# A change to a kernel

A Trainium2 kernel in raw Bass. Each change is traced through the code before it is run; then its result is given, and at the end why.

## The inputs

From the reference program:

~~~python
D_MODEL = 1024
BATCH = 1
SEQ = 1024
DEPTH = 1
HEAD_DIM = 64
MIX_WIDTH = D_MODEL
A_WIDTH = D_MODEL // 4
A_HEADS = A_WIDTH // HEAD_DIM
A_DK = HEAD_DIM
A_DV = HEAD_DIM
B_WIDTH = D_MODEL // 2
B_BLOCKS = B_WIDTH // HEAD_DIM
B_CONV = 4
LRU_C = 8.0
C_WIDTH = MIX_WIDTH - A_WIDTH - B_WIDTH
C_HEADS = C_WIDTH // HEAD_DIM
C_DV = HEAD_DIM
C_DK = C_DV // 2
C_GATE_RANK = 16
C_GATE_NORM = 16.0
CHUNK = 64
D_FF = 2688
FFN_CONV = 3
EPS = 1e-6
F_FLOOR = 1e-20
IN_SIZES = (A_HEADS * A_DK, A_HEADS * A_DK, A_HEADS * A_DV, A_HEADS * A_DV,
            B_WIDTH, B_WIDTH,
            C_HEADS * C_DK, C_HEADS * C_DK, C_WIDTH, C_WIDTH, C_GATE_RANK)
IN_SPLITS = tuple(int(s) for s in np.cumsum(IN_SIZES)[:-1])
IN_COLS = int(sum(IN_SIZES))
DEPTH_2 = 2
D_MIX = D_MODEL
DIFF_HEADS = D_MIX // 256
DIFF_QK_DIM = HEAD_DIM
DIFF_V_DIM = 2 * HEAD_DIM
DSA_HEADS = D_MIX // 256
DSA_DIM = HEAD_DIM
IDX_HEADS = D_MIX // 128
IDX_DIM = HEAD_DIM
FOX_HEADS = D_MIX // 256
def setup_inputs(seed=0):
    out = dict(first_inputs(seed))
    for name, value in second_inputs(seed + 1).items():
        if name != "x":
            out[name + "_2"] = value
    return out
def setup_inputs(seed=0):
    import zlib
    import numpy as np
    out = dict(_drawn_inputs(seed))
    spreads = {}
    factors = {'hgrn_norm': 3.836,
     'rg_b_a': 6.26,
     'rg_b_x': 4.231,
     'gla_b_gate': 4.09,
     'gla_norm': 3.833,
     'b_f_2': 64.0,
     'lam_q1_2': 4.803,
     'lam_k1_2': 7.592,
     'lam_q2_2': 3.426,
     'lam_k2_2': 3.443,
     'g_subln_2': 22.646}
    for name, (base, spread) in spreads.items():
        noise = np.random.default_rng([zlib.crc32(name.encode()), seed]).standard_normal(out[name].shape)
        drawn = base * np.exp(spread * noise) if base else spread * noise
        out[name] = jnp.asarray(drawn.astype(out[name].dtype))
    for name, factor in factors.items():
        out[name] = (out[name] * factor).astype(out[name].dtype)
    return out
~~~

## The kernel

This version passes the check below. Parts that the changes do not touch are left out, as marked.

~~~python
import math
from contextlib import ExitStack
import numpy as np
import concourse.bass as bass
from concourse import mybir
FP32 = mybir.dt.float32
BF16 = mybir.dt.bfloat16
INT32 = mybir.dt.int32
ACT = mybir.ActivationFunctionType
ALU = mybir.AluOpType
AX = mybir.AxisListType
P = 128
S = 1024
D = 1024
NT = S // P
KT = D // P
HALF = 512
# ... lines 18 to 29 left out
BISECTIONS = 32
QK_SCALE = 64 ** -0.5
LEVELS = [64, 32, 16, 8, 4, 2, 1]
# ... lines 33 to 44 stand in the diff
    def put(name, value):
        at, width = CONST_AT[name]
        c[:, at:at + width] = value
    put("ident", np.eye(P))
    j = np.arange(P)
    swap = np.zeros((P, P))
# ... lines 51 to 53 left out
    level = np.zeros((P, 7, 64))
    for n, b in enumerate(LEVELS):
        i = np.arange(64)
        block = i // b
        level[:, n, :] = (j[:, None] // (2 * b) == block[None, :]) & (j[:, None] % (2 * b) < b)
    put("level", level.reshape(P, -1))
    keep = np.ones(S)
    keep[::P] = 0.0
    put("keep", keep[None, :])
    pick = np.zeros((P, 4, P))
# ... lines 64 to 66 left out
    inv = (np.float32(10000.0) ** (-np.arange(0, 64, 2, dtype=np.float32) / np.float32(64))).astype(np.float32)
    angle = (np.arange(S, dtype=np.float32)[:, None] * inv[None, :]).astype(np.float32)
    cos, sin = np.cos(angle).T, np.sin(angle).T
# ... lines 70 to 72 left out
class Kit:
    def __init__(self, nc, ctx):
        self.nc, self.ctx = nc, ctx
        self.psum = ctx.enter_context(nc.psum_tensor("psum", [P, 8, HALF], FP32))
        self.sems, self.sem_ctx = [], ctx.enter_context(ExitStack())
    def sem(self, name):
        s = self.sem_ctx.enter_context(self.nc.semaphore(name))
        self.sems.append(s)
        return s
# ... lines 82 to 84 left out
            def _(sp):
                for sem in self.sems:
                    sp.sem_clear(sem)
        self.sem_ctx.close()
        self.sems = []
    def pair(self, n):
        return self.psum[:, 2 * n:2 * n + 2, :].rearrange("p b n -> p (b n)")
class Own:
    def __init__(self, eng, sem):
        self.eng, self.sem, self.n = eng, sem, 0
# ... lines 95 to 98 left out
    def wait(self, n=None):
# ... lines 100 to 103 left out
def sbuf(nc, stack, name, shape, dtype=FP32):
    return stack.enter_context(nc.sbuf_tensor(name, shape, dtype))[(slice(None),) * len(shape)]
def bcast(row_ap):
    return row_ap.partition_broadcast(P)
def norm_stage(kit, tag, X, XT, ident, gain, bias=None, eps=EPS, keep=False):
    nc = kit.nc
    layer = bias is not None
    gain_in, squares, stats, root, rows, turned, copied, dve_own = (
        kit.sem(f"{tag}_{n}") for n in ("gain_in", "squares", "stats", "root", "rows", "turned", "copied",
                                        "dve_own"))
    with ExitStack() as mem:
        G = sbuf(nc, mem, f"{tag}_G", [P, D])
        B = sbuf(nc, mem, f"{tag}_B", [P, D]) if layer else None
        H = None if keep else sbuf(nc, mem, f"{tag}_H", [P, 2, D])
# ... lines 118 to 123 left out
        inv = sbuf(nc, mem, f"{tag}_inv", [P, NT])
        with nc.Block() as block:
            @block.sync
            def _(sp):
                sp.dma_start(G[:, :], bcast(gain)).then_inc(gain_in, 16)
                if layer:
                    sp.dma_start(B[:, :], bcast(bias)).then_inc(gain_in, 16)
# ... lines 131 to 147 left out
            def _(dve):
# ... lines 149 to 159 left out
                for t in range(NT):
# ... lines 161 to 163 left out
                    if layer:
# ... lines 165 to 167 left out
                        dve.tensor_tensor(out, out, B[:, :], ALU.add).then_inc(rows, 1)
                    else:
                        dve.scalar_tensor_tensor(out, X[:, t, :], inv[:, t:t + 1], G[:, :],
                                                 ALU.mult, ALU.mult).then_inc(rows, 1)
            @block.tensor
            def _(pe):
                for t in range(NT):
                    src = X[:, t, :] if keep else H[:, t % 2, :]
                    pe.wait_ge(rows, t + 1)
                    if t >= 2:
                        pe.wait_ge(copied, t - 1)
                    for k in range(KT):
                        last = pe.transpose(kit.pair(t % 2)[:, k * P:(k + 1) * P],
                                            src[:, k * P:(k + 1) * P], ident)
                    last.then_inc(turned, 1)
# ... lines 183 to 189 stand in the diff
    products, taken_act, taken_dve, act_own, dve_own, scaled, swapped = (
        kit.sem(f"{tag}_{n}") for n in ("products", "taken_act", "taken_dve", "act_own", "dve_own",
                                        "scaled", "swapped"))
    last_use = {}
    for u, unit in enumerate(units):
        for i in unit.items:
            last_use[i] = u
    by_act = [u for u, unit in enumerate(units) if unit.by == "act"]
    by_dve = [u for u, unit in enumerate(units) if unit.by != "act"]
    ropes = [u for u, unit in enumerate(units) if unit.by == "rope"]
    with ExitStack() as mem:
# ... lines 201 to 207 stand in the diff
                    eng.wait_ge(taken_act, by_act.index(u) + 1)
                elif units[u].by == "rope":
                    eng.wait_ge(scaled, ropes.index(u) + 1)
                else:
                    eng.wait_ge(taken_dve, [v for v in by_dve if units[v].by == "dve"].index(u) + 1)
            @block.sync
            def _(sp):
# ... lines 215 to 221 stand in the diff
                    pe.wait_ge(scaled, n + 1)
                    if n >= 1:
                        pe.wait_ge(taken_dve, n)
                    for c in range(2):
                        last = pe.matmul(kit.pair(3)[:, c * HALF:(c + 1) * HALF], swap,
                                         rot[:, n % 2, c * HALF:(c + 1) * HALF], start=True, stop=True)
                    last.then_inc(swapped, 1)
                for u, unit in enumerate(units):
                    for i in unit.items:
                        pe.wait_ge(w_in[i % slots], 16 * (i // slots + 1))
# ... lines 232 to 234 left out
                    if unit.kind == "feature":
                        m = unit.width
                        w = W[:, unit.items[0] % slots, 0:KT * m].rearrange("p (k m) -> p k m", k=KT)
                        for c in range(2):
                            for k in range(KT):
                                last = pe.matmul(out[0:m, c * HALF:(c + 1) * HALF], w[:, k, :],
# ... lines 241 to 251 stand in the diff
                        swap_halves(ropes.index(u - 1))
                if len(units) - 1 in ropes:
                    swap_halves(len(ropes) - 1)
            @block.scalar
            def _(act):
                own = Own(act, act_own)
                for u in by_act:
                    act.wait_ge(products, u + 1)
                    units[u].take(act, kit.pair(u % n_pairs), own).then_inc(taken_act, 1)
            @block.vector
# ... lines 262 to 276 stand in the diff
                        dve.scalar_tensor_tensor(rot[:, n % 2, :], out, scale, sin, ALU.mult,
                                                 ALU.mult).then_inc(scaled, 1)
# ... lines 279 to 285 stand in the diff
                        units[u].take(dve, out, own).then_inc(taken_dve, 1)
                if pending:
                    add_partner(*pending.pop())
def copy_into(dst, rows=P, scale=1.0):
    width = dst.free_size()
    return lambda act, psum, own: act.activation(dst, psum[0:rows, 0:width], ACT.Copy, scale=scale)
def copy_into_dve(dst):
    width = dst.free_size()
    return lambda dve, psum, own: dve.tensor_copy(dst, psum[:, 0:width])
def rglru_stage(kit, BX, BG, XT, spare, d):
    nc = kit.nc
    NB = 4
    params, blocks, zeroed, ready, conv, gates, sig, decay, root, gelu, own_d, own_a, done = (
        kit.sem(f"lru_{n}") for n in ("params", "blocks", "zeroed", "ready", "conv", "gates", "sig", "decay",
                                      "root", "gelu", "own_d", "own_a", "done"))
    with ExitStack() as mem:
# ... lines 302 to 304 left out
        A = BX[:, :, 3:3 + S]
        W = spare.rearrange("p (n j m) -> p n j m", n=2, j=NB)
        par = sbuf(nc, mem, "lru_par", [P, 8, NB])
        tmp = sbuf(nc, mem, "lru_tmp", [P, 6, NB])
        with nc.Block() as block:
            @block.sync
            def _(sp):
                with nc.allow_non_contiguous_dma(reason="a few hundred per-channel parameters"):
                    for n, src in enumerate([d["rg_conv_w"][k] for k in range(4)]
                                            + [d["rg_conv_b"], d["rg_b_a"], d["rg_b_x"], d["rg_lambda"]]):
                        sp.dma_start(par[:, n, :], src.rearrange("(j p) -> p j", p=P)).then_inc(params, 16)
                sp.wait_ge(zeroed, 1)
                for n, src in enumerate((d["rg_w_a"], d["rg_w_x"])):
                    for half in range(2):
                        sp.dma_start(W[half * 64:half * 64 + 64, n, :, half * 64:half * 64 + 64],
                                     src.rearrange("(j two) i o -> two i j o", two=2)[half]
                                     ).then_inc(blocks, 16)
            @block.gpsimd
            def _(pool):
                pool.memset(W[:, :, :, :], 0.0).then_inc(zeroed, 1)
# ... lines 325 to 374 left out
            def _(pe):
                pe.wait_ge(blocks, 16 * 4)
                for j in range(NB):
                    pe.wait_ge(conv, j + 1)
                    for n in range(2):
                        if j >= 2:
                            pe.wait_ge(sig, 2 * (j - 2) + n + 1)
                        for c in range(2):
                            last = pe.matmul(kit.pair(2 * n + j % 2)[:, c * HALF:(c + 1) * HALF],
                                             W[:, n, j, :], XC[:, j, c * HALF:(c + 1) * HALF],
                                             start=True, stop=True)
                        last.then_inc(gates, 1)
# ... lines 387 to 411 left out
def gate_prep_stage(kit, AF, AK, CLR, LF, spare, d):
# ... lines 413 to 415 left out
    with ExitStack() as mem:
        par = sbuf(nc, mem, "gp_par", [P, 3])
        lb = sbuf(nc, mem, "gp_lb", [P, 4])
        UP = sbuf(nc, mem, "gp_UP", [16, P])
# ... lines 420 to 422 left out
            def _(sp):
                with nc.allow_non_contiguous_dma(reason="a few hundred per-channel parameters"):
                    sp.dma_start(par[:, 0:2], d["hgrn_lower_bounds"].rearrange("(j p) -> p j", p=P)
                                 ).then_inc(params, 16)
                    sp.dma_start(par[:, 2:3], d["gla_b_gate"].rearrange("(j p) -> p j", p=P)
                                 ).then_inc(params, 16)
                sp.dma_start(UP[:, :], d["gla_w_gate_up"]).then_inc(params, 16)
            @block.tensor
            def _(pe):
                pe.wait_ge(params, 48)
                for c in range(2):
                    last = pe.matmul(kit.pair(0)[:, c * HALF:(c + 1) * HALF], UP[:, :],
                                     CLR[:, c * HALF:(c + 1) * HALF], start=True, stop=True)
                last.then_inc(low, 1)
# ... lines 437 to 475 left out
def gla_stage(kit, Q, K, LF, VA, VC, O, XT, spare, ident, level, keep):
    nc = kit.nc
    NL = len(LEVELS)
# ... lines 479 to 484 left out
    tiles = [(0, 64, 0), (1, 64, 0), (2, 32, 0)]
    units = []
    for g, dk, _ in tiles:
        for u in range(P // dk // 2):
            units.append((g, dk, u))
    with ExitStack() as mem:
        QK = XT[:, 0:NL, :]
        C = XT[:, NL, :]
        Z = spare
        QE = sbuf(nc, mem, "gla_QE", [P, S])
        KL = sbuf(nc, mem, "gla_KL", [P, S])
        EL = sbuf(nc, mem, "gla_EL", [P, NT])
        KLT = sbuf(nc, mem, "gla_KLT", [P, S])
        SC = sbuf(nc, mem, "gla_SC", [P, 2, 2, P])
# ... lines 499 to 674 left out
def head_norm_stage(kit, tag, O, parts, heads, width, gains, eps, copies, ident, scale=None, silu=True):
    nc = kit.nc
    gain_in, sq, root, gated, sums, rows, turned, copied, own_d = (
        kit.sem(f"{tag}_{n}") for n in ("gain_in", "sq", "root", "gated", "sums", "rows", "turned", "copied",
                                        "own_d"))
    W = heads * width
    with ExitStack() as mem:
        G = sbuf(nc, mem, f"{tag}_G", [P, W])
        SQ = sbuf(nc, mem, f"{tag}_SQ", [P, 2, W])
# ... lines 684 to 687 left out
            def _(sp):
                at = 0
                for g, n in gains:
                    sp.dma_start(G[:, at:at + n], bcast(g)).then_inc(gain_in, 16)
                    at += n
# ... lines 693 to 734 left out
            def _(pe):
                for t in range(NT):
                    pe.wait_ge(rows, t + 1)
                    if t >= 2:
                        pe.wait_ge(copied, t - 1)
                    for n, (c, _) in enumerate(copies):
                        last = pe.transpose(kit.pair(t % 2)[:, n * P:(n + 1) * P],
                                            O[:, t, c * P:(c + 1) * P], ident)
                    last.then_inc(turned, 1)
def residual_stage(kit, tag, tiles, w_view, X, alpha, chunk):
    nc = kit.nc
    K = len(tiles)
    n_chunks = D // chunk
    w_in = [kit.sem(f"{tag}_w_in{s}") for s in range(2)]
    products, added = kit.sem(f"{tag}_products"), kit.sem(f"{tag}_added")
    with ExitStack() as mem:
        W = sbuf(nc, mem, f"{tag}_W", [P, 2, K, chunk])
        with nc.Block() as block:
            @block.sync
            def _(sp):
                for c in range(n_chunks):
                    if c >= 2:
                        sp.wait_ge(products, NT * (c - 1))
                    sp.dma_start(W[:, c % 2, :, :], w_view[:, :, c * chunk:(c + 1) * chunk]
                                 ).then_inc(w_in[c % 2], 16)
            @block.tensor
            def _(pe):
                for c in range(n_chunks):
                    pe.wait_ge(w_in[c % 2], 16 * (c // 2 + 1))
                    for t in range(NT):
                        n = c * NT + t
                        if n >= 8:
                            pe.wait_ge(added, n - 7)
                        for k in range(K):
                            last = pe.matmul(kit.psum[:, n % 8, 0:chunk], tiles[k][:, t * P:(t + 1) * P],
                                             W[:, c % 2, k, :], start=k == 0, stop=k == K - 1)
                        last.then_inc(products, 1)
            @block.vector
            def _(dve):
                for n in range(n_chunks * NT):
                    c, t = divmod(n, NT)
                    dve.wait_ge(products, n + 1)
                    x = X[:, t, c * chunk:(c + 1) * chunk]
                    dve.scalar_tensor_tensor(x, x, alpha, kit.psum[:, n % 8, 0:chunk], ALU.mult, ALU.add
                                             ).then_inc(added, 1)
def ffn_stage(kit, XT, PROD, d):
    nc = kit.nc
    SLOTS = 3
    w_in = [kit.sem(f"ffn_w_in{s}") for s in range(2 * SLOTS)]
    params, padded, products, gate_out, conv, gelu, prod, own_d = (
        kit.sem(f"ffn_{n}") for n in ("params", "padded", "products", "gate_out", "conv", "gelu", "prod", "own_d"))
    with ExitStack() as mem:
        W = sbuf(nc, mem, "ffn_W", [P, SLOTS, 2, KT * P])
# ... lines 788 to 790 left out
        with nc.Block() as block:
            @block.sync
            def _(sp):
                with nc.allow_non_contiguous_dma(reason="per-channel parameters"):
                    for n in range(4):
                        src = d["ffn_conv_w"][n] if n < 3 else d["ffn_conv_b"]
                        sp.dma_start(par[:, n, :], src.rearrange("(f p) -> p f", p=P)).then_inc(params, 16)
                for s in range(SLOTS):
                    for n, w in enumerate(("ffn_w_gate", "ffn_w_val")):
                        sp.dma_start(W[:, s, n, :], d[w][s]).then_inc(w_in[2 * s + n], 16)
                with sp.Fori(1, FT // SLOTS) as i:
                    for s in range(SLOTS):
                        for n, w in enumerate(("ffn_w_gate", "ffn_w_val")):
                            sp.wait_ge(products, 2 * (SLOTS * i + s - SLOTS) + n + 1)
                            sp.dma_start(W[:, s, n, :], d[w][SLOTS * i + s]).then_inc(w_in[2 * s + n], 16)
# ... lines 806 to 866 left out
            def _(dve):
# ... lines 868 to 870 left out
                for f in range(FT):
# ... lines 872 to 880 left out
                    dve.scalar_tensor_tensor(Y[:, s, :], g[:, 1:1 + S], par[:, 1, f:f + 1], Y[:, s, :],
                                             ALU.mult, ALU.add).then_inc(conv, 1)
                    if f >= 1:
                        finish(dve, f - 1)
                finish(dve, FT - 1)
# ... lines 886 to 891 stand in the diff
        BG = sbuf(nc, mix, "BG", [P, 4, S])
        gla = ExitStack()
        VA = sbuf(nc, gla, "VA", [P, NT, 512])
        VC = sbuf(nc, gla, "VC", [P, NT, 512])
        Q = sbuf(nc, gla, "Q", [P, 3, S])
        K = sbuf(nc, gla, "K", [P, 3, S])
# ... lines 898 to 900 left out
        BX = sbuf(nc, lru, "BX", [P, 4, 3 + S])
        dst = ([Q[:, 0, :], Q[:, 1, :], AF[:, 0, :], AF[:, 1, :]] + [BX[:, j, 3:3 + S] for j in range(4)]
               + [BG[:, j, :] for j in range(4)] + [Q[:, 2, :], K[:, 2, :]])
        items = [(d["w_in_feat"][m], S) for m in range(14)] + [(d["w_in_lr"], KT * 16)]
        items += [(d["w_in_tok"][k * P:(k + 1) * P, :], 1024) for k in range(KT)]
        units = []
        for m in range(14):
            scale = 32 ** -0.5 if m == 12 else 1.0
            take = copy_into(dst[m], scale=scale) if m % 2 == 0 else copy_into_dve(dst[m])
            units.append(Unit("feature", [m], P, "act" if m % 2 == 0 else "dve", take))
        units.append(Unit("feature", [14], 16, "act", copy_into(CLR[:, :], rows=16)))
        for t in range(NT):
            def take(eng, psum, own, t=t):
                if t % 2:
                    own(eng.tensor_copy(VA[:, t, :], psum[:, 0:512]))
                    return eng.tensor_copy(VC[:, t, :], psum[:, 512:1024])
                eng.activation(VA[:, t, :], psum[:, 0:512], ACT.Copy)
                return eng.activation(VC[:, t, :], psum[:, 512:1024], ACT.Copy)
            units.append(Unit("token", list(range(15, 23)), 1024, "dve" if t % 2 else "act", take, t))
        product_stage(kit, "win", XT, items, units)
        pad = kit.sem("pad")
        with nc.Block() as block:
            @block.gpsimd
            def _(pool):
                pool.memset(BX[:, :, 0:3], 0.0).then_inc(pad, 1)
        rglru_stage(kit, BX, BG, XT, K[:, 0, :], d)
        lru.close()
# ... lines 928 to 934 stand in the diff
                        [(n, OT[:, n, :]) for n in range(4)], ident)
# ... lines 936 to 941 stand in the diff
        ffn_stage(kit, XT, PROD, d)
        residual_stage(kit, "down", [PROD[:, f, :] for f in range(FT)],
                       d["ffn_w_down"].rearrange("(k p) n -> p k n", p=P), X, 1.0, 256)
    norm_stage(kit, "finalnorm", X, XT, ident, d["norm_final"], keep=True)
# ... lines 946 to 949 left out
def index_stage(kit, IQ, IW, IS, AM, causal):
    nc = kit.nc
    scored, bent, added, done, own_d = (kit.sem(f"ix_{n}") for n in ("scored", "bent", "added", "done", "own_d"))
    H = 8
    with ExitStack() as mem:
        R = sbuf(nc, mem, "ix_R", [P, 2, S])
        with nc.Block() as block:
            @block.tensor
            def _(pe):
                for t in range(NT):
                    n = P * (t + 1)
                    for h in range(H):
# ... lines 962 to 972 stand in the diff
                for j in range(NT * H):
                    n = P * (j // H + 1)
                    act.wait_ge(scored, j + 1)
                    if j >= 2:
                        act.wait_ge(added, j - 1)
                    act.activation(R[:, j % 2, 0:n], kit.pair(j % 2)[:, 0:n], ACT.Relu).then_inc(bent, 1)
            @block.vector
            def _(dve):
                own = Own(dve, own_d)
                for t in range(NT):
# ... lines 983 to 997 left out
                    dve.tensor_tensor(out[:, t * P:n], out[:, t * P:n], causal, ALU.add).then_inc(done, 1)
                dve.wait_ge(done, NT)
def topk_stage(kit, IS, AM, MB, causal):
    nc = kit.nc
    T0 = TOPK // P
    N = NT - T0
    own_d = kit.sem("tk_own_d")
# ... lines 1005 to 1014 stand in the diff
                own = Own(dve, own_d)
                own(dve.memset(ones, 1.0))
                own(dve.memset(MB[:, 0:keys_at(T0)], 0.0))
# ... lines 1018 to 1040 left out
                for t in range(T0, NT):
# ... lines 1042 to 1048 left out
                    own(dve.tensor_scalar(left[:, m:m + 1], cnt[:, m:m + 1], -1.0, float(TOPK), ALU.mult, ALU.add))
                    own.then(dve.tensor_tensor(B[:, 0:n], B[:, 0:n], A[:, 0:n], ALU.subtract))
                    own.then(dve.tensor_tensor_scan(R[:, 0:n], ones[:, 0:n], B[:, 0:n], 0.0, ALU.mult, ALU.add))
                    own.then(dve.scalar_tensor_tensor(B[:, 0:n], R[:, 0:n], left[:, m:m + 1], B[:, 0:n],
                                                      ALU.is_le, ALU.mult))
# ... lines 1054 to 1061 stand in the diff
    J = len(jobs)
    RING = 3
    LAG = 2 if maps == 2 else 1
    groups = []
    for j, (t, h) in enumerate(jobs):
        for b in range(0, t + 1, 4):
            groups.append((j, b, min(t + 1, b + 4)))
    scored, greatest, exped, ready, turned, taken_a, taken_v, summed, out, own_d = (
        kit.sem(f"{tag}_{n}") for n in ("scored", "greatest", "exped", "ready", "turned", "taken_a", "taken_v",
# ... lines 1071 to 1073 left out
    with ExitStack() as mem:
        PR = sbuf(nc, mem, f"{tag}_PR", [P, RING, maps, S])
        PT = sbuf(nc, mem, f"{tag}_PT", [P, 2, NT, P])
        nmax = sbuf(nc, mem, f"{tag}_nmax", [P, J, maps])
        sums = sbuf(nc, mem, f"{tag}_sums", [P, J, maps])
        inv = sbuf(nc, mem, f"{tag}_inv", [P, J, 3])
        with nc.Block() as block:
            @block.tensor
            def _(pe):
                def scores(j):
                    t, h = jobs[j]
                    n = P * (t + 1)
                    for m in range(maps):
# ... lines 1087 to 1089 left out
                        for c in range(0, n, HALF):
# ... lines 1091 to 1095 left out
                            if decay:
                                lhs, rhs = decay(h, c, e)
                                last = pe.matmul(dst[:, c:e], lhs, rhs, start=False, stop=not more)
                            if more:
                                a = c if masked_all else t * P
                                last = pe.matmul(dst[:, a:e], identb, mask(t, a, e), start=False, stop=True)
                        last.then_inc(scored, 1)
                def turn(j):
# ... lines 1104 to 1107 left out
                    for g in groups_of(j):
# ... lines 1109 to 1111 left out
                        for b in range(b0, b1):
                            last = pe.transpose(kit.psum[:, 4 + g % 2, (b - b0) * P:(b - b0 + 1) * P],
                                                PR[:, j % RING, 0, b * P:(b + 1) * P], ident)
                        last.then_inc(turned, 1)
                def weigh(j):
                    t, h = jobs[j]
                    g = groups_of(j)[-1]
                    pe.wait_ge(taken_a, g // 2 + 1)
                    if g:
                        pe.wait_ge(taken_v, (g + 1) // 2)
# ... lines 1122 to 1128 stand in the diff
                    if j < J:
                        scores(j)
                    if 0 <= j - LAG < J:
# ... lines 1132 to 1134 left out
            def take_group(eng, g, sem, copy):
# ... lines 1136 to 1139 left out
                copy(PT[:, j % 2, b0:b1, :].rearrange("p b n -> p (b n)"),
                     kit.psum[:, 4 + g % 2, 0:(b1 - b0) * P]).then_inc(sem, 1)
# ... lines 1142 to 1159 left out
            def _(dve):
# ... lines 1161 to 1168 left out
                def norms(j):
                    dve.wait_ge(exped, (j + 1) * maps)
                    own(dve.reciprocal(inv[:, j, 0:maps], sums[:, j, :]))
                    if maps == 2:
                        n = P * (jobs[j][0] + 1)
                        own.wait()
                        own.then(dve.scalar_tensor_tensor(inv[:, j, 2:3], sums[:, j, 0:1], inv[:, j, 1:2],
                                                          minus_lam, ALU.mult, ALU.mult))
                        dve.scalar_tensor_tensor(PR[:, j % RING, 0, 0:n], PR[:, j % RING, 1, 0:n],
                                                 inv[:, j, 2:3], PR[:, j % RING, 0, 0:n],
                                                 ALU.mult, ALU.add).then_inc(ready, 1)
                def result(j):
# ... lines 1181 to 1187 stand in the diff
                        maxima(j)
                    if 0 <= j - 1 < J:
                        norms(j - 1)
                    if 0 <= j - LAG < J:
                        for g in groups_of(j - LAG):
                            if g % 2:
                                take_group(dve, g, taken_v, lambda o, i: dve.tensor_copy(o, i))
# ... lines 1195 to 1201 stand in the diff
        LV = sbuf(nc, mem, "pr_LV", [P, 4, 64])
        dots = sbuf(nc, mem, "pr_dots", [P, 2])
        init = sbuf(nc, mem, "pr_init", [P, 2])
        bf = sbuf(nc, mem, "pr_bf", [4, 1])
        E = sbuf(nc, mem, "pr_E", [4, S])
        ones = sbuf(nc, mem, "pr_ones", [4, S])
        with nc.Block() as block:
            @block.sync
            def _(sp):
                for n, name in enumerate(("lam_q1_2", "lam_q2_2", "lam_k1_2", "lam_k2_2")):
                    sp.dma_start(LV[:, n, :], bcast(d[name][l])).then_inc(params, 16)
                sp.dma_start(init, bcast(d["lam_init"][l])).then_inc(params, 16)
                with nc.allow_non_contiguous_dma(reason="four gate biases"):
                    sp.dma_start(bf, d["b_f_2"][l].rearrange("(p o) -> p o", o=1)).then_inc(params, 16)
            @block.scalar
            def _(act):
                act.wait_ge(params, 96)
                act.activation(E, FF, ACT.Abs, bias=bf).then_inc(own_a, 1)
                act.wait_ge(own_a, 1)
                act.activation(E, E, ACT.Exp, scale=-1.0).then_inc(own_a, 1)
                act.wait_ge(own_a, 2)
                act.activation(E, E, ACT.Ln, bias=1.0).then_inc(exps, 1)
                act.wait_ge(ff, 1)
                act.activation(dots, dots, ACT.Exp).then_inc(exps, 1)
            @block.vector
            def _(dve):
# ... lines 1228 to 1230 left out
                own(dve.tensor_copy(causalb, causal))
                own(dve.tensor_scalar(IW, VS[:, :, 64:72], IDX_SCALE, None, ALU.mult))
                dve.wait_ge(params, 96)
                own.then(dve.tensor_tensor(LV[:, 0:2, :], LV[:, 0:2, :], LV[:, 2:4, :], ALU.mult))
                dve.tensor_reduce(dots, LV[:, 0:2, :], AX.X, ALU.add).then_inc(ff, 1)
# ... lines 1236 to 1247 stand in the diff
    pick = C("pick").rearrange("p (h n) -> p h n", h=4)
    w_feat, w_tok = d["w2_feat"][l], d["w2_tok"][l]
    attn = ExitStack()
    with attn:
# ... lines 1252 to 1307 stand in the diff
    with ExitStack() as gates:
        GT = sbuf(nc, gates, "GT", [P, NT, D])
        items = [(w_tok[k * P:(k + 1) * P, 840:1864], 1024) for k in range(KT)]
        units = [Unit("token", list(range(KT)), 1024, "act",
                      lambda act, psum, own, t=t: act.activation(GT[:, t, :], psum, ACT.Silu), t)
# ... lines 1313 to 1319 left out
def second_block(kit, X, XT, C, d):
    nc = kit.nc
    with ExitStack() as mem:
        ROPE = sbuf(nc, mem, "ROPE", [P, 2 * S])
        LAM = sbuf(nc, mem, "LAM", [P, 2])
        OM = sbuf(nc, mem, "OM2", [P, NT, D])
        tables = kit.sem("tables")
        with nc.Block() as block:
            @block.sync
            def _(sp):
                sp.dma_start(ROPE, d["constants"][:, ROPE_AT:ROPE_AT + 2 * S]).then_inc(tables, 16)
                sp.wait_ge(tables, 16)
        kit.clear_semaphores()
        with nc.Fori(0, DEPTH_2) as l:
            layer(kit, l, X, XT, C, ROPE[:, 0:S], ROPE[:, S:2 * S], LAM, OM, d)
            kit.clear_semaphores()
def build(nc, d, out):
    ctx = ExitStack()
    with ctx:
# ... lines 1339 to 1345 stand in the diff
        loaded = kit.sem("loaded")
        with nc.Block() as block:
# ... lines 1348 to 1354 stand in the diff
        stored = kit.sem("stored")
        with nc.Block() as block:
            @block.sync
            def _(sp):
                sp.dma_start(out.rearrange("(t p) n -> p t n", p=P), X[:, :, :]).then_inc(stored, 16)
                sp.wait_ge(stored, 16)
# ... lines 1361 to 1366 left out
def layout(inputs):
# ... lines 1368 to 1374 left out
    at = np.cumsum([0, 256, 256, 256, 256, 512, 512, 128, 128, 256, 256, 16])
# ... lines 1376 to 1381 left out
    at = np.cumsum([0, 512, 512, 512, 256, 64, 64, 512, 64, 8, 256, 256, 256, 4, 1024])
    feats, toks, narrow = [], [], []
    for l in range(DEPTH_2):
        dq, dk, dv, sq, sk, sv, iq, ik, iw, fq, fk, fv, ff, gate = [
            a["w_in_2"][l][:, at[n]:at[n + 1]] for n in range(14)]
# ... lines 1387 to 1406 left out
~~~

## The check

Each version is built for the chip and then run in the instruction-level simulator with its race detector on. The run must end, and the outputs must be finite and agree with the reference within bounds. A version can fail by a data race, a semaphore race, a deadlock, NaN or inf, wrong values, a read of memory that it has not written, or a refusal by the build. The simulator fills memory that was never written with NaN and refuses most reads of bytes that still belong to an earlier tile.

## Change 1, to the kernel above

~~~diff
--- before.py
+++ after.py
@@ -33,12 +33,13 @@
 CONST_AT = {}
 def _const_columns():
     at = 0
-    for name, width in (("ident", P), ("swap", P), ("causal", P), ("level", 7 * 64), ("keep", S),
-                        ("pick", 4 * P), ("cos", S), ("sin", S)):
+    for name, width in (("ident", P), ("swap", P), ("causal", P), ("pick", 4 * P),
+                        ("level", 7 * 64), ("keep", S), ("cos", S), ("sin", S)):
         CONST_AT[name] = (at, width)
         at += width
     return at
 CONST_WIDTH = _const_columns()
+FIRST_AT = CONST_AT["level"][0]
 ROPE_AT = CONST_AT["cos"][0]
 def constants():
     c = np.zeros((P, CONST_WIDTH), np.float32)
@@ -183,7 +184,7 @@
 class Unit:
     def __init__(self, kind, items, width, by, take, t=0):
         self.kind, self.items, self.width, self.by, self.take, self.t = kind, items, width, by, take, t
-def product_stage(kit, tag, XT, items, units, slots=8, rope=None, place=None):
+def product_stage(kit, tag, XT, items, units, slots=8, rope=None, place=None, rot_place=None):
     nc = kit.nc
     n_pairs = 3 if rope else 4
     w_in = [kit.sem(f"{tag}_w_in{s}") for s in range(slots)]
@@ -201,7 +202,8 @@
         W = sbuf(nc, mem, f"{tag}_W", [P, slots, 1024]) if place is None else place
         if rope:
             cos, sin, swap = rope
-            rot = sbuf(nc, mem, f"{tag}_rot", [P, 2, S])
+            rot = sbuf(nc, mem, f"{tag}_rot", [P, 2, S]) if rot_place is None else rot_place
+            straight = sbuf(nc, mem, f"{tag}_straight", [P, 2, S])
         with nc.Block() as block:
             def wait_taken(eng, u):
                 if units[u].by == "act":
@@ -215,7 +217,10 @@
                 for i, (src, width) in enumerate(items):
                     if i >= slots:
                         sp.wait_ge(products, last_use[i - slots] + 1)
-                    sp.dma_start(W[:, i % slots, 0:width], src).then_inc(w_in[i % slots], 16)
+                    dst = W[:, i % slots, 0:width]
+                    if len(src.shape) == 3:
+                        dst = dst.rearrange("p (a n) -> p a n", a=src.shape[1])
+                    sp.dma_start(dst, src).then_inc(w_in[i % slots], 16)
             @block.tensor
             def _(pe):
                 def swap_halves(n):
@@ -241,11 +246,13 @@
                                                  XT[:, k, c * HALF:(c + 1) * HALF],
                                                  start=k == 0, stop=k == KT - 1)
                     else:
+                        pack = KT // len(unit.items)
                         for c in range(0, unit.width, HALF):
                             e = min(unit.width, c + HALF)
                             for k in range(KT):
+                                at = (k % pack) * unit.width
                                 last = pe.matmul(out[:, c:e], XT[:, k, unit.t * P:(unit.t + 1) * P],
-                                                 W[:, unit.items[k] % slots, c:e],
+                                                 W[:, unit.items[k // pack] % slots, at + c:at + e],
                                                  start=k == 0, stop=k == KT - 1)
                     last.then_inc(products, 1)
                     if u - 1 in ropes:
@@ -262,15 +269,23 @@
             def _(dve):
                 own = Own(dve, dve_own)
                 pending = []
-                def add_partner(n, dst):
+                def add_partner(n, dst, split):
                     dve.wait_ge(swapped, n + 1)
-                    dve.tensor_tensor(dst, dst, kit.pair(3), ALU.add).then_inc(taken_dve, 1)
+                    if split is None:
+                        dve.tensor_tensor(dst, dst, kit.pair(3), ALU.add).then_inc(taken_dve, 1)
+                        return
+                    for i, tile in enumerate(split):
+                        half = slice(64 * i, 64 * i + 64)
+                        last = dve.tensor_tensor(tile[half, :], dst[half, :], kit.pair(3)[half, :], ALU.add)
+                    last.then_inc(taken_dve, 1)
                 for u in by_dve:
                     dve.wait_ge(products, u + 1)
                     out = kit.pair(u % n_pairs)
                     if units[u].by == "rope":
                         n = ropes.index(u)
-                        dst, scale = units[u].take
+                        dst, scale, split = units[u].take
+                        if split is not None:
+                            dst = straight[:, n % 2, :]
                         own(dve.scalar_tensor_tensor(dst, out, scale, cos, ALU.mult, ALU.mult))
                         if n >= 2:
                             dve.wait_ge(swapped, n - 1)
@@ -279,7 +294,7 @@
                         own.wait()
                         if pending:
                             add_partner(*pending.pop())
-                        pending.append((n, dst))
+                        pending.append((n, dst, split))
                     else:
                         if pending:
                             add_partner(*pending.pop())
@@ -886,6 +901,15 @@
 def first_block(kit, X, XT, C, d):
     nc = kit.nc
     ident = C("ident")
+    tables = ExitStack()
+    FIRST = sbuf(nc, tables, "FIRST", [P, ROPE_AT - FIRST_AT])
+    level, keep = FIRST[:, 0:7 * 64], FIRST[:, 7 * 64:]
+    first_in = kit.sem("first_in")
+    with nc.Block() as block:
+        @block.sync
+        def _(sp):
+            sp.dma_start(FIRST, d["constants"][:, FIRST_AT:ROPE_AT]).then_inc(first_in, 16)
+            sp.wait_ge(first_in, 16)
     norm_stage(kit, "mixnorm", X, XT, ident, d["norm_mix"])
     mix = ExitStack()
     with mix:
@@ -928,7 +952,7 @@
         OM = sbuf(nc, gla, "OM", [P, NT, 512])
         LF = sbuf(nc, gla, "LF", [P, 3, S])
         gate_prep_stage(kit, AF, K[:, 0:2, :], CLR, LF, XT, d)
-        gla_stage(kit, Q, K, LF, VA, VC, OM, XT, AF, ident, C("level"), C("keep"))
+        gla_stage(kit, Q, K, LF, VA, VC, OM, XT, AF, ident, level, keep)
         OT = XT
         head_norm_stage(kit, "hn", OM, [(0, 256, VA[:, :, 256:512]), (256, 256, VC[:, :, 256:512])], 8, 64,
                         [(d["hgrn_norm"], 256), (d["gla_norm"], 256)], EPS,
@@ -936,6 +960,7 @@
         gla.close()
         tiles = [OT[:, 0, :], OT[:, 1, :]] + [BG[:, j, :] for j in range(4)] + [OT[:, 2, :], OT[:, 3, :]]
         residual_stage(kit, "wout", tiles, d["w_out"].rearrange("(k p) n -> p k n", p=P), X, 1.0, 512)
+    tables.close()
     norm_stage(kit, "ffnnorm", X, XT, ident, d["norm_ffn"])
     with ExitStack() as mem:
         PROD = sbuf(nc, mem, "PROD", [P, FT, S])
@@ -962,11 +987,10 @@
                         j = t * H + h
                         if j >= 2:
                             pe.wait_ge(bent, j - 1)
-                        rows = slice(64 * (h % 2), 64 * (h % 2) + 64)
                         for c in range(0, n, HALF):
                             e = min(n, c + HALF)
-                            last = pe.matmul(kit.pair(j % 2)[:, c:e], IQ[rows, h // 2, t * P:(t + 1) * P],
-                                             IQ[rows, 4, c:e], start=True, stop=True)
+                            last = pe.matmul(kit.pair(j % 2)[:, c:e], IQ[:, h // 2, t * P:(t + 1) * P],
+                                             IQ[:, 4 + h % 2, c:e], start=True, stop=True)
                         last.then_inc(scored, 1)
             @block.scalar
             def _(act):
@@ -1005,10 +1029,10 @@
     with ExitStack() as mem:
         lo, hi, mid, cnt, left = (sbuf(nc, mem, f"tk_{n}", [P, N]) for n in ("lo", "hi", "mid", "cnt", "left"))
         ge = sbuf(nc, mem, "tk_ge", [P, 2, N], INT32)
-        A = sbuf(nc, mem, "tk_A", [P, S])
-        B = sbuf(nc, mem, "tk_B", [P, S])
+        A = sbuf(nc, mem, "tk_A", [P, S], BF16)
+        B = sbuf(nc, mem, "tk_B", [P, S], BF16)
         R = sbuf(nc, mem, "tk_R", [P, S])
-        ones = sbuf(nc, mem, "tk_ones", [P, S])
+        ones = sbuf(nc, mem, "tk_ones", [P, S], BF16)
         with nc.Block() as block:
             @block.vector
             def _(dve):
@@ -1054,8 +1078,15 @@
                     own.then(dve.tensor_tensor(A[:, 0:n], A[:, 0:n], B[:, 0:n], ALU.add))
                     own.then(dve.tensor_scalar(MB[:, keys_at(t):keys_at(t) + n], A[:, 0:n], 1.0, -NEG,
                                                ALU.subtract, ALU.mult))
+def clear_stage(kit, tag, tiles):
+    done = kit.sem(f"{tag}_done")
+    with kit.nc.Block() as block:
+        @block.gpsimd
+        def _(pool):
+            for t in tiles:
+                pool.memset(t, 0.0).then_inc(done, 1)
 def attend_stage(kit, tag, heads, q, k, v, dv, O, out_at, ident, identb, mask, masked_all, decay=None,
-                 minus_lam=None):
+                 minus_lam=None, v_at=lambda h: 0):
     nc = kit.nc
     maps = 2 if minus_lam is not None else 1
     jobs = [(t, h) for t in range(NT) for h in range(heads)]
@@ -1122,7 +1153,7 @@
                     if j >= 2:
                         pe.wait_ge(out, j - 1)
                     for b in range(t + 1):
-                        last = pe.matmul(kit.psum[:, 6 + j % 2, 0:dv], PT[:, j % 2, b, :], v(h, b),
+                        last = pe.matmul(kit.psum[:, 6 + j % 2, 0:P], PT[:, j % 2, b, :], v(h, b),
                                          start=b == 0, stop=b == t)
                     last.then_inc(summed, 1)
                 for j in range(J + LAG + 1):
@@ -1181,7 +1212,8 @@
                     t, h = jobs[j]
                     at = out_at + h * dv
                     dve.wait_ge(summed, j + 1)
-                    dve.tensor_scalar(O[:, t, at:at + dv], kit.psum[:, 6 + j % 2, 0:dv], inv[:, j, 0:1], None,
+                    a = v_at(h)
+                    dve.tensor_scalar(O[:, t, at:at + dv], kit.psum[:, 6 + j % 2, a:a + dv], inv[:, j, 0:1], None,
                                       ALU.mult).then_inc(out, 1)
                 for j in range(J + LAG + 1):
                     if j < J:
@@ -1195,7 +1227,7 @@
                     if 0 <= j - LAG - 1 < J:
                         own.wait()
                         result(j - LAG - 1)
-def prepare_stage(kit, l, LAM, IW, VS, FF, NEGC, identb, causalb, ident, causal, d):
+def prepare_stage(kit, l, LAM, IW, VS, FF, identb, causalb, ident, causal, d):
     nc = kit.nc
     params, ff, exps, own_d, own_a = (kit.sem(f"pr_{n}") for n in ("params", "ff", "exps", "own_d", "own_a"))
     with ExitStack() as mem:
@@ -1236,12 +1268,15 @@
                 dve.wait_ge(exps, 1)
                 own.then(dve.tensor_scalar(FF, FF, bf, 0.0, ALU.add, ALU.min))
                 own.then(dve.tensor_tensor(FF, FF, E, ALU.subtract))
-                own(dve.tensor_tensor_scan(NEGC, ones, FF, 0.0, ALU.mult, ALU.subtract))
+                own(dve.tensor_tensor_scan(FF, ones, FF, 0.0, ALU.mult, ALU.subtract))
                 dve.wait_ge(exps, 2)
                 own.then(dve.tensor_tensor(LAM[:, 0:1], dots[:, 1:2], dots[:, 0:1], ALU.subtract))
                 own(dve.tensor_tensor(LAM[:, 0:1], LAM[:, 0:1], init[:, 0:1], ALU.subtract))
                 own(dve.tensor_copy(LAM[:, 1:2], init[:, 1:2]))
                 own.wait()
+def packed(w, c, e):
+    return [(w[2 * k * P:(2 * k + 2) * P, c:e].rearrange("(a p) n -> p a n", a=2), 2 * (e - c))
+            for k in range(KT // 2)]
 def layer(kit, l, X, XT, C, cos, sin, LAM, OM, d):
     nc = kit.nc
     ident, causal, swap = C("ident"), C("causal"), C("swap")
@@ -1252,56 +1287,68 @@
         identb = sbuf(nc, attn, "identb", [P, P], BF16)
         causalb = sbuf(nc, attn, "causalb", [P, P], BF16)
         early = ExitStack()
-        SQ = sbuf(nc, early, "SQ", [P, 3, S])
-        FQ = sbuf(nc, early, "FQ", [P, 4, S])
+        SQ = sbuf(nc, early, "SQ", [P, 4, S])
+        FQ = sbuf(nc, early, "FQ", [P, 6, S])
         VS = sbuf(nc, early, "VS", [P, NT, 328])
         FF = sbuf(nc, early, "FF", [4, S])
-        NEGC = sbuf(nc, early, "NEGC", [4, S])
         IW = sbuf(nc, early, "IW", [P, NT, 8])
         AM = sbuf(nc, early, "AM", [P, NT])
         MB = sbuf(nc, early, "MB", [P, KEYS], BF16)
         index = ExitStack()
-        IQ = sbuf(nc, index, "IQ", [P, 5, S])
+        IQ = sbuf(nc, index, "IQ", [P, 6, S])
         items = [(w_feat[m], S) for m in range(12)] + [(d["w2_ff"][l], KT * 4)]
-        items += [(w_tok[k * P:(k + 1) * P, 0:328], 328) for k in range(KT)]
-        dst = [SQ[:, j, :] for j in range(3)] + [IQ[:, j, :] for j in range(5)]
+        items += packed(w_tok, 0, 328)
+        dst = [SQ[:, 0, :], SQ[:, 1, :], None] + [IQ[:, j, :] for j in range(4)] + [None]
+        split = {2: (SQ[:, 2, :], SQ[:, 3, :]), 7: (IQ[:, 4, :], IQ[:, 5, :])}
         units = []
+        def take_keys(pair):
+            def take(act, psum, own):
+                act.activation(FQ[0:64, 2 + 2 * pair, :], psum[0:64, :], ACT.Copy)
+                return act.activation(FQ[64:P, 3 + 2 * pair, :], psum[64:P, :], ACT.Copy)
+            return take
         for m in range(12):
             if m < 8:
-                units.append(Unit("feature", [m], P, "rope", (dst[m], QK_SCALE if m < 2 else 1.0)))
+                units.append(Unit("feature", [m], P, "rope", (dst[m], QK_SCALE if m < 2 else 1.0,
+                                                              split.get(m))))
+            elif m < 10:
+                units.append(Unit("feature", [m], P, "act", copy_into(FQ[:, m - 8, :], scale=QK_SCALE)))
             else:
-                units.append(Unit("feature", [m], P, "act",
-                                  copy_into(FQ[:, m - 8, :], scale=QK_SCALE if m < 10 else 1.0)))
+                units.append(Unit("feature", [m], P, "act", take_keys(m - 10)))
         units.append(Unit("feature", [12], 4, "act", copy_into(FF, rows=4)))
         for t in range(NT):
-            units.append(Unit("token", list(range(13, 21)), 328, "act", copy_into(VS[:, t, :]), t))
-        product_stage(kit, "pa", XT, items, units, rope=(cos, sin, swap), place=OM)
-        prepare_stage(kit, l, LAM, IW, VS, FF, NEGC, identb, causalb, ident, causal, d)
+            units.append(Unit("token", list(range(13, 17)), 328, "act", copy_into(VS[:, t, :]), t))
+        clear_stage(kit, "za", [t[64 * (1 - i % 2):64 * (2 - i % 2), :] for i, t in enumerate(
+            [SQ[:, 2, :], SQ[:, 3, :], IQ[:, 4, :], IQ[:, 5, :]] + [FQ[:, 2 + j, :] for j in range(4)])])
+        product_stage(kit, "pa", XT, items, units, rope=(cos, sin, swap), place=OM,
+                      rot_place=MB[:, 0:4 * S].bitcast(FP32).rearrange("p (a n) -> p a n", a=2))
+        prepare_stage(kit, l, LAM, IW, VS, FF, identb, causalb, ident, causal, d)
         IS = OM.rearrange("p t n -> p (t n)")[:, 0:KEYS]
         index_stage(kit, IQ, IW, IS, AM, causal)
         topk_stage(kit, IS, AM, MB, causal)
         index.close()
         late = ExitStack()
-        def half(h):
-            return slice(64 * (h % 2), 64 * (h % 2) + 64)
-        attend_stage(kit, "sp", 4, lambda h, m, t: SQ[half(h), h // 2, t * P:(t + 1) * P],
-                     lambda h, m, c, e: SQ[half(h), 2, c:e], lambda h, b: VS[:, b, 0:64], 64, OM, 512,
+        attend_stage(kit, "sp", 4, lambda h, m, t: SQ[:, h // 2, t * P:(t + 1) * P],
+                     lambda h, m, c, e: SQ[:, 2 + h % 2, c:e], lambda h, b: VS[:, b, 0:P], 64, OM, 512,
                      ident, identb, lambda t, c, e: MB[:, keys_at(t) + c:keys_at(t) + e], True)
-        attend_stage(kit, "fg", 4, lambda h, m, t: FQ[half(h), h // 2, t * P:(t + 1) * P],
-                     lambda h, m, c, e: FQ[half(h), 2 + h // 2, c:e],
-                     lambda h, b: VS[:, b, 72 + 64 * h:136 + 64 * h], 64, OM, 768, ident, identb,
+        attend_stage(kit, "fg", 4, lambda h, m, t: FQ[:, h // 2, t * P:(t + 1) * P],
+                     lambda h, m, c, e: FQ[:, 2 + h, c:e],
+                     lambda h, b: VS[:, b, 72 + P * (h // 2):200 + P * (h // 2)], 64, OM, 768, ident, identb,
                      lambda t, c, e: causalb, False,
-                     decay=lambda h, c, e: (pick[0:4, h, :], NEGC[:, c:e]))
+                     v_at=lambda h: 64 * (h % 2),
+                     decay=lambda h, c, e: (pick[0:4, h, :], FF[:, c:e]))
         early.close()
-        DQ = sbuf(nc, late, "DQ", [P, 8, S])
+        DQ = sbuf(nc, late, "DQ", [P, 12, S])
         DV = sbuf(nc, late, "DV", [P, NT, 512])
         items = [(w_feat[12 + m], S) for m in range(8)]
-        items += [(w_tok[k * P:(k + 1) * P, 328:840], 512) for k in range(KT)]
-        units = [Unit("feature", [m], P, "rope", (DQ[:, m, :], QK_SCALE if m < 4 else 1.0)) for m in range(8)]
-        units += [Unit("token", list(range(8, 16)), 512, "act", copy_into(DV[:, t, :]), t) for t in range(NT)]
-        product_stage(kit, "pd", XT, items, units, rope=(cos, sin, swap))
-        attend_stage(kit, "df", 4, lambda h, m, t: DQ[64 * m:64 * m + 64, h, t * P:(t + 1) * P],
-                     lambda h, m, c, e: DQ[64 * m:64 * m + 64, 4 + h, c:e],
+        items += packed(w_tok, 328, 840)
+        units = [Unit("feature", [m], P, "rope", (DQ[:, m, :], QK_SCALE, None)) for m in range(4)]
+        units += [Unit("feature", [m], P, "rope", (None, 1.0, (DQ[:, 2 * m - 4, :], DQ[:, 2 * m - 3, :])))
+                  for m in range(4, 8)]
+        units += [Unit("token", list(range(8, 12)), 512, "act", copy_into(DV[:, t, :]), t) for t in range(NT)]
+        clear_stage(kit, "zd", [DQ[64 * (1 - m % 2):64 * (2 - m % 2), 4 + m, :] for m in range(8)])
+        product_stage(kit, "pd", XT, items, units, slots=4, rope=(cos, sin, swap))
+        attend_stage(kit, "df", 4, lambda h, m, t: DQ[:, h, t * P:(t + 1) * P],
+                     lambda h, m, c, e: DQ[:, 4 + 2 * h + m, c:e],
                      lambda h, b: DV[:, b, 128 * h:128 * h + 128], 128, OM, 0, ident, identb,
                      lambda t, c, e: causalb, False, minus_lam=LAM[:, 0:1])
         late.close()
@@ -1339,7 +1386,7 @@
         kit = Kit(nc, ctx)
         X = sbuf(nc, ctx, "X", [P, NT, D])
         XT = sbuf(nc, ctx, "XT", [P, KT, S])
-        CONST = sbuf(nc, ctx, "CONST", [P, ROPE_AT])
+        CONST = sbuf(nc, ctx, "CONST", [P, FIRST_AT])
         def C(name):
             at, width = CONST_AT[name]
             return CONST[:, at:at + width]
@@ -1348,7 +1395,7 @@
             @block.sync
             def _(sp):
                 sp.dma_start(X[:, :, :], d["x"].rearrange("(t p) n -> p t n", p=P)).then_inc(loaded, 16)
-                sp.dma_start(CONST[:, :], d["constants"][:, 0:ROPE_AT]).then_inc(loaded, 16)
+                sp.dma_start(CONST[:, :], d["constants"][:, 0:FIRST_AT]).then_inc(loaded, 16)
                 sp.wait_ge(loaded, 32)
         first_block(kit, X, XT, C, d)
         second_block(kit, X, XT, C, d)
~~~

### Trace

1. Hunks in order.
 - Constants: `pick` moves ahead of `level`; new `FIRST_AT`.
 - `product_stage`: `rot_place`, new SBUF `straight` [P,2,S], 3-D weight DMA into W, packed token indices.
 - `add_partner`: a split form writing two tiles.
 - `first_block`: SBUF `FIRST`, semaphore `first_in`; gla reads its slices.
 - `index_stage`: 128-row operands, IQ slots 4 and 5.
 - `topk_stage`: A, B, `ones` become BF16.
 - New `clear_stage` on gpsimd.
 - `attend_stage`: PSUM bank 6+j%2 columns 0:P, `v_at`.
 - `prepare_stage`: scan in place on FF; NEGC gone.
 - `layer`: shapes of SQ, FQ, IQ, DQ, item lists, `slots=4` for pd, rot placed in MB.
 - `build`: CONST shortened.

2. Constants. Three 128-wide tables and `pick` 512 give FIRST_AT = 896. `level` 448 and `keep` 1024 follow, so ROPE_AT = 2368 as before. FIRST is 1472 wide: `FIRST[:, 0:7 * 64]` is level, `FIRST[:, 7 * 64:]` is 1024 columns of keep. `put` writes by name. The printed uses of C are ident, causal, swap and pick, all below 896. The DMA is followed by `sp.wait_ge(first_in, 16)` inside its block. `tables.close()` comes after the mix stack is closed, so the order is last in, first out, and gla, the only printed reader, has ended.

3. Packed tokens. In pa, item 13+k holds rows 256k to 256k+255 as [P,2,328], 656 columns of the 1024. For k=0, 5, 7 the matmul takes `unit.items[k // pack]` = 13, 15, 16 at offset `(k % pack) * unit.width` = 0, 328, 328. Row block 5 is the second half of item 15, which is right. In pd the width is 512, so 2*512 fills a slot exactly. Win and the gates list eight items: pack=1, at=0, the old index.

4. Can `slots=4` in pd stall? Item 4 waits `products` ≥ 1, item 7 waits 4, items 8 to 11 wait 5 to 8. PE reaches unit 8 after eight features and then waits 16*3 on every slot, whose loads need only products up to 8. All four token items occupy distinct slots 0..3. No cycle. In pa items 13 to 16 occupy slots 5, 6, 7, 0; item 16 waits for item 8's unit, products ≥ 9.

5. Split ropes. In pa, m=2 and m=7 have `dst` None, replaced by `straight[:, n % 2, :]` before use. The first DVE op fills it, `own.wait()` in the same trip completes it, and `add_partner` reads it later: the read after write is closed. Half 0 goes to `tile[0:64]`, half 1 to `tile[64:128]`, with dst and `pair(3)` on the same partitions: one SBUF input and one PSUM input, legal. Only the second op increments `taken_dve`; does it vouch for the first? The Trainium skill describes the Vector queue as strict FIFO, with the next op held until the pipe empties, so the later completion covers the earlier one here. PE's `swap_halves(n)` waits `taken_dve` ≥ n before rewriting bank pair 3.

6. Reuse of `straight` in pd: n=4 and n=6 share slot 0. The DVE order is rope 5's two ops, add_partner(4) reading slot 0, then rope 6's write. Reader and writer share one in-order engine, the reader first; this is a write after read, and the stale-read hazard the DRAIN warning gives concerns reads after writes. In pa the slots are 0 (n=2) and 1 (n=7), with no reuse.

7. Are the untouched halves initialised? In `clear_stage` "za", i even clears 64:128 and i odd 0:64. SQ 2 and IQ 4 receive data in 0:64, SQ 3 and IQ 5 in 64:128. FQ[2+j] has i=4+j; `take_keys` writes rows 0:64 of 2 and 4, rows 64:128 of 3 and 5. Complements match. "zd" clears rows 64:128 of DQ 4, 6, 8, 10 and 0:64 of the odd ones; unit m=4 targets 4 and 5, m=7 targets 10 and 11. The memsets sit in an earlier block than the products; the kernel's `pad` block has the same form. The clears and writes are in any case on disjoint partitions, and the readers come stages later.

8. Does contraction over 128 rows keep values? The zero rows of each key remove the other head. Index h=5: query tile 2, key 4+1, rows 64:128, as the old `rows` gave. Fg h=3: query 1, key FQ 5. Df h=2, m=1: query DQ 2, key 4+4+1=9, from unit m=6, which targets 8 and 9. Sp key 2+h%2 likewise. All four agree.

9. Value columns. Sp multiplies VS 0:128 and keeps 0:64. Fg h=3 reads 200:328 and takes PSUM 64:128, VS columns 264:328, the old 72+192. The end 328 is the width of VS, which `copy_into(VS[:, t, :])` fills. Df keeps `v_at` 0 and 128 columns. The bank holds 512, so 0:P fits.

10. MB as rot: 4096 bf16 are 8192 bytes, 2048 fp32, [P,2,1024]. KEYS as the triangle 128*36 = 4608 covers it. `topk_stage`, three stages later, writes MB with `dve.memset(MB[:, 0:keys_at(T0)], 0.0)` and the per-t writes before sp reads it. OM still serves as W and then IS. MB is not otherwise printed as used before topk.

11. FF scan: the two ops before it use `own.then`, which is called after the instruction is issued, hence issue then wait. The scan reads and writes the same element stream, one pattern; `own.wait()` ends the stage before PE uses FF in `decay`. E's Abs read of FF precedes, through `exps`.

12. BF16 in topk. A, B hold comparison results: B−A, `is_le` times B, A+B, A−1 are 0, ±1, exact in bf16. Running ranks go to R, still FP32, so counts to 1024 survive. The bisection lines between are left out; whether A holds anything besides masks there is not shown.

13. Space, in bytes, against about 212,800. X, XT, OM 98304; CONST 3584; ROPE 8192; LAM 32 padded; identb and causalb 512: 110624. Early: SQ 16384, FQ 24576, VS 10496, FF 4096, IW 256, AM 32, MB 9216 = 65056; IQ 24576. Sum 200256. Pa adds `straight` 8192: 208448. Prepare adds 1024+96+8192: 209568. Topk adds R 4096, three of 2048, and at most 224 of narrow tiles: 210688. Pd: 110624 + DQ 49152 + DV 16384 + W 16384 + rot and straight 16384 = 208928. Df: 176160 + 24576 + 8192 + under 1 KiB = about 209.8 thousand. Every stage stays below. The first block's sum is unchanged, 896+1472 columns.

14. Weighing. No certain fault appears in the printed lines. The residual risks are the omitted bisection lines with bf16 masks, and the tight SBUF. The riskiest new access is the full 128-row key read, whose zero half is closed by the complementary slices given to `clear_stage`. The forecast is a pass.

Verdict before the run: it passes the check (chance of passing: 82 in 100).

### Result

The version failed with a data race.

~~~text
RaceCondition: Single-core race (core 0)
WRITE(pd_straight) without proper synchronization with prior op READ(pd_straight) which is DVE instruction #1526, but this WRITE is only synchronized with DVE instructions through #1524.
Prior Instruction I-10106 : DVE TensorTensor wait:S[pd_swapped]>=5 out=[dt.float32@DQ_set+4096:[[12288, 64], [1, 1024]]] in=[dt.float32@pd_straight_set:[[2048, 64], [1, 1024]], dt.float32@psum_set+3072:[[4096, 64], [1, 1024]]] op=AluOpType.add 
Current Instruction I-10109 : DVE TensorScalarPtr wait:S[pd_products]>=7 out=[dt.float32@pd_straight_set:[[2048, 128], [1, 1024]]] in=[dt.float32@psum_set:[[4096, 128], [1, 1024]], 1, dt.float32@ROPE_set:[[2048, 128], [1, 1024]]] op0=AluOpType.mult reverse0=False op1=AluOpType.mult reverse1=False apply_transpose=False is_tensor_scalar_addr=False is_scalar_tensor_tensor=True is_tensor_tensor_scan=False negate_second_output=False  update:S[pd_dve_own]++1
~~~

## Trying a fix

The message says that the write of `pd_straight` (I-10109, `pd_products` >= 7, so rope n=6) is ordered only after DVE instructions through #1524, while the prior read is #1526. That read, I-10106, waits `pd_swapped` >= 5: it is the first half of `add_partner(4)`, reading slot 0. Rope 5's `own.wait()` covers only its first operation; both partner adds are issued after it, and only `taken_dve` reports them. Rope 6 reuses slot `n % 2` = 0 without waiting for it. The change set this off with `dst = straight[:, n % 2, :]`; step 6 took queue order as sufficient. A repair can make rope n wait for partner n-2, that is `taken_dve` >= n-1. Placed at the slot choice, the wait serves every split rope and leaves direct destinations alone.

~~~diff
--- before.py
+++ after.py
@@ -287,4 +287,6 @@
                         if split is not None:
                             dst = straight[:, n % 2, :]
+                            if n >= 2:
+                                dve.wait_ge(taken_dve, n - 1)
                         own(dve.scalar_tensor_tensor(dst, out, scale, cos, ALU.mult, ALU.mult))
                         if n >= 2:
~~~

Before rope 6 the adds of partners 0 to 4 have been issued, giving exactly five increments of `taken_dve`, so the wait for 5 can end and covers both halves of partner 4. Later increments follow the wait on the same engine. In pa, n=2 waits for 1 and n=7 for 6, also already issued. No space or semaphore is added. What remains is a later fault hidden so far, chiefly in the left-out bisection lines with bf16 masks. Chance of passing: 86 in 100.

The patched version passed the check.

The run confirms that the message's pair was the failing one and that this check finds no further fault behind it; the patched version was not run on a chip. The body of `Own.wait` is left out; that rope 5's wait covers only its first operation rests on the message, whose #1524 is two instructions before the read #1526, with rope 5's second operation between them. The patch cures the fault with a true completion order and keeps the change whole. It orders more than reuse needs: only n=6 and n=7 in pd rewrite a slot, while n=4 and n=5 there and n=2 and n=7 in pa wait too.

## Why change 1 failed

The deciding rule: in this check a DVE write after a DVE read of the same bytes needs a wait or an explicit drain between them, and queue order does not count. Before the change each rope wrote its own final tile, so no rope's destination was reused.

Harm on a chip is unlikely by the Trainium skill's Vector page. Its model, which no vendor document describes, holds an operation until every earlier Vector instruction has finished when an input or the output starts in another quadrant than the last one in that memory. The second half of partner 4 starts at partition 64, and rope 6's first write, the next DVE operation, starts at partition 0, so by that model the write is held. The checker does not credit this.

The trace in hindsight. Step 6 went wrong. It named the exact pair and then closed it with "Reader and writer share one in-order engine, the reader first". That took issue order for completion order, and it used a warning about reads after writes to dismiss the reverse case. It also left out that n=5 and n=7 share slot 1 in pd.

The printed code showed the gap. `add_partner` signals `taken_dve`, and no printed DVE line of the failing version waits on it. The neighbouring `rot` slots do have a guard, `dve.wait_ge(swapped, n - 1)`, but it stands after the `straight` write and counts PE work.

Step 5 says without exception that the next operation is held until the pipe empties, though the page lets an operation that is not held start earlier. Its conclusion stands by the page's model, since the second half starts in another quadrant than the first and is therefore held. The patched version still signals on the second half only, and it passed.

Step 13's topk total should be 210720 with its own figure of 224, not 210688; it is still below about 212,800. Step 14's pass inherits step 6's error.

To carry over. When a change puts a rotating scratch buffer between two DVE operations, look for a semaphore wait or an explicit drain that covers the last reader of a slot before its next writer; this checker does not accept the shared in-order queue as that order.
